# A change to a kernel

A Trainium2 kernel in raw Bass. Each change is traced through the code before it is run; then its result is given, and at the end why.

## The inputs

From the reference program:

~~~python
D_MODEL = 1024
BATCH = 1
SEQ = 1024
DEPTH = 1
SB_HEADS = 16
SB_HEAD_DIM = 64
SB_WIDTH = SB_HEADS * SB_HEAD_DIM
SB_BLOCK = 128
GLA_HEADS = 4
GLA_KEY_WIDTH = D_MODEL // 2
GLA_VALUE_WIDTH = D_MODEL
GLA_DK = GLA_KEY_WIDTH // GLA_HEADS
GLA_DV = GLA_VALUE_WIDTH // GLA_HEADS
GLA_GATE_RANK = 16
GLA_GATE_TAU = 16.0
GLA_CHUNK = 64
D_FF = -(-8 * D_MODEL // (3 * 256)) * 256
RMS_EPS = 1e-6
IN_SIZES = (SB_WIDTH, SB_WIDTH, SB_WIDTH,
            GLA_KEY_WIDTH, GLA_KEY_WIDTH, GLA_VALUE_WIDTH, GLA_VALUE_WIDTH, GLA_GATE_RANK,
            D_MODEL, D_MODEL)
IN_WIDTH = sum(IN_SIZES)
kernel_name = "hybrid_stickbreak_gla_gated_block"
_drawn_inputs = setup_inputs
def setup_inputs(seed: int = 0) -> dict:
    key = jax.random.key(seed)
    ks = jax.random.split(key, 16)
    f32 = jnp.float32
    nrm = lambda k, shape, fan_in: jax.random.normal(k, shape, f32) * (fan_in ** -0.5)
    gain = lambda k, shape: 1.0 + 0.02 * jax.random.normal(k, shape, f32)
    return {
        "x": jax.random.normal(ks[0], (BATCH, SEQ, D_MODEL), f32),
        "norm1_g": gain(ks[1], (DEPTH, D_MODEL)),
        "w_in": nrm(ks[2], (DEPTH, D_MODEL, IN_WIDTH), D_MODEL),
        "sb_q_norm_g": gain(ks[3], (DEPTH, SB_HEAD_DIM)),
        "sb_k_norm_g": gain(ks[4], (DEPTH, SB_HEAD_DIM)),
        "gla_gate_w2": nrm(ks[5], (DEPTH, GLA_GATE_RANK, GLA_KEY_WIDTH), GLA_GATE_RANK),
        "gla_gate_b": 0.1 * jax.random.normal(ks[6], (DEPTH, GLA_KEY_WIDTH), f32),
        "gla_out_norm_g": gain(ks[7], (DEPTH, GLA_DV)),
        "w_branch_sb": nrm(ks[8], (DEPTH, SB_WIDTH, D_MODEL), SB_WIDTH),
        "w_branch_gla": nrm(ks[9], (DEPTH, GLA_VALUE_WIDTH, D_MODEL), GLA_VALUE_WIDTH),
        "w_out": nrm(ks[10], (DEPTH, D_MODEL, D_MODEL), D_MODEL),
        "norm2_g": gain(ks[11], (DEPTH, D_MODEL)),
        "w_ffn_gate": nrm(ks[12], (DEPTH, D_MODEL, D_FF), D_MODEL),
        "w_ffn_up": nrm(ks[13], (DEPTH, D_MODEL, D_FF), D_MODEL),
        "w_ffn_down": nrm(ks[14], (DEPTH, D_FF, D_MODEL), D_FF),
    }
def setup_inputs(seed=0):
    import zlib
    import numpy as np
    out = dict(_drawn_inputs(seed))
    spreads = {}
    factors = {'norm1_g': 3.243,
     'sb_q_norm_g': 22.578,
     'sb_k_norm_g': 29.11,
     'gla_gate_b': 3.792,
     'gla_out_norm_g': 8.0,
     'norm2_g': 11.349}
    for name, (base, spread) in spreads.items():
        noise = np.random.default_rng([zlib.crc32(name.encode()), seed]).standard_normal(out[name].shape)
        drawn = base * np.exp(spread * noise) if base else spread * noise
        out[name] = __import__('jax').numpy.asarray(drawn.astype(out[name].dtype))
    for name, factor in factors.items():
        out[name] = (out[name] * factor).astype(out[name].dtype)
    return out
~~~

## The kernel

This version passes the check below. Parts that the changes do not touch are left out, as marked.

~~~python
from contextlib import ExitStack
import numpy as np
import concourse.bass as bass
from concourse import mybir
F32 = mybir.dt.float32
F32R = mybir.dt.float32r
I32 = mybir.dt.int32
BF16 = mybir.dt.bfloat16
ALU = mybir.AluOpType
ACT = mybir.ActivationFunctionType
AX_X = mybir.AxisListType.X
ds = bass.ds
P = 128
S = 1024
D = 1024
KT = D // P
TT = S // P
HALF = 512
NH = S // HALF
EPS = 1e-6
SB_HEADS, SB_DH = 16, 64
# ... lines 22 to 26 left out
TAU = 16.0
# ... lines 28 to 31 left out
def need(eng, sem, value):
    if isinstance(value, int) and value <= 0:
        return
    eng.wait_ge(sem, value)
class Chain:
    def __init__(self, eng, sem):
        self.eng, self.sem, self.base, self.n = eng, sem, 0, 0
# ... lines 39 to 48 left out
class Weights:
    def __init__(self, nc, ctx, name, ring):
        self.nc, self.ring, self.base = nc, ring, 0
        sb = lambda n, dt: ctx.enter_context(nc.sbuf_tensor(f"{name}_{n}", [P, ring, D], dt))
        sem = lambda n: ctx.enter_context(nc.semaphore(f"{name}_{n}"))
        self.ones = ctx.enter_context(nc.sbuf_tensor(f"{name}_ones", [P, 64], F32))
# ... lines 55 to 58 left out
    def prime_pool(self, pool):
        self.nc.gpsimd.memset(self.ones[:], 1.0).then_inc(self.rounded, 1)
        pool.wait_ge(self.rounded, 1)
        pool.sem_inc(self.ready, self.ring)
# ... lines 63 to 72 left out
    def split(self, pool, lot, step, done=None):
# ... lines 74 to 79 left out
        self.nc.gpsimd.tensor_scalar(hi[:, 64:D], raw[:, 64:D], 1.0, 0.0, ALU.mult, ALU.add).then_inc(self.rounded, 1)
        pool.wait_ge(self.rounded, self.base + lot + step + 2)
        for at in (slice(0, D // 2), slice(D // 2, D)):
# ... lines 83 to 90 left out
def project_part(nc, acc, wt, xt, half, part, parts):
    (w_hi, w_lo), (x_hi, x_lo) = wt, xt
    steps = [(a, b, k) for a, b in ((w_hi, x_hi), (w_hi, x_lo), (w_lo, x_hi)) for k in range(KT)]
    per = len(steps) // parts
    ins = None
    for n in range(part * per, (part + 1) * per):
        a, b, k = steps[n]
        ins = nc.tensor.matmul(acc, a[:, k, :], b[:, k, half * HALF:(half + 1) * HALF],
                               start=(n == 0), stop=(n == len(steps) - 1))
    return ins
def constants(nc, ctx):
    sb = lambda n, shape, dt: ctx.enter_context(nc.sbuf_tensor(n, shape, dt))
    c = {
        "ident": sb("ident", [P, P], F32), "ident_b": sb("ident_b", [P, P], BF16),
# ... lines 105 to 128 left out
    for _ in range(3):
        rsqrt_newton(nc, chain, ms, y, u)
def norm_transposed(nc, c, name, src, x, g_all, ssq, gain, hT, W, following):
# ... lines 132 to 135 left out
    with ExitStack() as ctx:
        sb = lambda n, shape, dt=F32: ctx.enter_context(nc.sbuf_tensor(f"{name}_{n}", shape, dt))
        sem = lambda n: ctx.enter_context(nc.semaphore(f"{name}_{n}"))
# ... lines 139 to 141 left out
        bank = [ctx.enter_context(nc.psum_tensor(f"{name}_t{i}", [P, 4, P], F32)) for i in range(BANKS)]
# ... lines 143 to 147 left out
        t_done = sem("t_done")
# ... lines 149 to 153 left out
        with nc.Block() as block:
            @block.sync
            def _(sp):
# ... lines 157 to 163 left out
            def _(act):
# ... lines 165 to 170 left out
                def high(i):
                    for half in range(2):
                        act.wait_ge(t_done, 2 * i + half + 1)
                        nc.scalar.copy(block_of(h_hi, i, half), bank[(2 * i + half) % BANKS][:]).then_inc(hi_done, 1)
# ... lines 175 to 184 left out
            def _(pool):
# ... lines 186 to 190 left out
            def _(dve):
                chain = Chain(dve, dve_step)
                dve.sem_inc(lo_done, BANKS)
# ... lines 194 to 199 left out
                def scale(i):
# ... lines 201 to 204 left out
                def low(i):
                    for half in range(2):
                        dve.wait_ge(hi_done, 2 * i + half + 1)
                        nc.vector.tensor_tensor(block_of(h_lo, i, half), bank[(2 * i + half) % BANKS][:],
                                                block_of(h_hi, i, half), ALU.subtract).then_inc(lo_done, 1)
# ... lines 210 to 218 left out
            def _(pe):
                pe.wait_ge(const_made, CONSTANTS)
                for i in range(TT):
                    pe.wait_ge(xg_ready, i + 1)
                    for half in range(2):
# ... lines 224 to 227 left out
                            ins = nc.tensor.transpose(bank[u][:, q, :], xg[:, i, k * P:(k + 1) * P], c["ident"][:])
                        ins.then_inc(t_done, 1)
SLOTS = 32
SCORE_SLOT = [0, 1, 2, 3, 4, 5, 6, 7, 9, 11, 12, 13, 14, 15, 16, 17]
SCORE_STEPS = [(hh, tb) for hh in range(2) for tb in range(TT)]
WEIGHT_STEPS = [(hh, g, j) for hh in range(2) for g in range(NH) for j in range(4 * g + 4)]
WEIGHT_SLOT = list(range(6, 10)) + list(range(11, 31))
NSC, NWT = len(SCORE_STEPS), len(WEIGHT_STEPS)
# ... lines 236 to 247 left out
BRANCH_SLOT = 22
BRANCH_TILES = 6
BRANCH_RING = 3
# ... lines 251 to 257 stand in the diff
        ps = lambda n, shape: ctx.enter_context(nc.psum_tensor(f"sb_{n}", shape, F32))
        sem = lambda n: ctx.enter_context(nc.semaphore(f"sb_{n}"))
        qs = [sb(f"qs{e}", [P, S], F32R) for e in range(2)]
        kh = [sb(f"kh{e}", [P, S], F32R) for e in range(2)]
        kl = [sb(f"kl{e}", [P, S], F32R) for e in range(2)]
        k_new = sb("k_new", [P, S], F32)
        q_st = sb("q_st", [P, 2, S], F32R)
        k_st = sb("k_st", [P, 2, S], F32R)
        sq = sb("sq", [P, NH, HALF], F32)
        gains = sb("gains", [P, 2], F32)
        ms = sb("ms", [P, 2, TT * 2], F32)
# ... lines 269 to 279 stand in the diff
        o_low = sb("o_low", [SB_DH, HALF], F32)
        og = sb("og", [P, BRANCH_RING, S], F32)
        G = [ps(f"g{h}", [P, HALF]) for h in range(NH)]
        Z = [z0, ps("z1", [P, S])]
        T = ps("t", [P, HALF])
        O = ps("o", [P, HALF])
        g_loaded, gains_made = sem("g_loaded"), sem("gains_made")
        g_done = [sem(f"g_done{h}") for h in range(NH)]
        g_free = [sem(f"g_free{h}") for h in range(NH)]
        sq_ready = sem("sq_ready")
        k_rs_ready = sem("k_rs_ready")
        q_scale_ready = sem("q_scale_ready")
        q_high, k_high = sem("q_high"), sem("k_high")
        split_done = sem("split_done")
# ... lines 294 to 302 stand in the diff
        vt_done = sem("vt_done")
        v_high = sem("v_high")
        v_ready = sem("v_ready")
        av_done = sem("av_done")
        o_free = sem("o_free")
# ... lines 308 to 312 left out
        g_uses = lambda it: 7 + 7 * it
        t_uses = lambda it: NWT * it
        def rows_used(it, e, tb):
            before = WEIGHT_STEPS.index((0, tb // 4, tb)) + 1
            return t_uses(it) + before + (NWT if e == 1 else NWT // 2)
# ... lines 318 to 325 left out
        with nc.Block() as block:
            @block.sync
            def _(sp):
# ... lines 329 to 346 left out
                def send_gate(half, use, row):
                    sp.wait_ge(g_free[half], use + 2)
# ... lines 349 to 352 left out
                def send_o(it):
                    sp.wait_ge(o_free, 4 * it + 5)
                    sp.dma_start(osb_t[ds(it * P, P), :], ot[:]).then_inc(ot_out, 16)
# ... lines 356 to 382 left out
                sp.wait_ge(z_done, NSC * PAIRS)
# ... lines 384 to 391 left out
            @block.gpsimd
            def _(pool):
                W.split(pool, 0, 1)
# ... lines 395 to 409 stand in the diff
                    else:
                        splits = {0: (5, 0), 10: (6, 1), 19: (7, 3), 25: (8, 6)}
                    for s in range(SLOTS):
# ... lines 413 to 420 stand in the diff
                pe.sem_inc(av_done, 2)
                pe.sem_inc(t_done, NWT)
                def fill(it_units, step, eighth, use):
# ... lines 424 to 426 left out
                    if part == 0:
                        pe.wait_ge(g_free[half], use + 1)
# ... lines 429 to 431 left out
                def mean_squares(prep, x, half, use):
                    pe.wait_ge(sq_ready, 4 * prep + 2 * x + half + 1)
                    pe.wait_ge(g_free[half], use + 1)
# ... lines 435 to 438 left out
                def spread_k_rs(prep, half, use):
                    pe.wait_ge(k_rs_ready, prep + 1)
                    pe.wait_ge(g_free[half], use + 1)
                    for t in range(TT // 2):
                        ins = nc.tensor.transpose(G[half][:, t * P:(t + 1) * P], k_rs[:, half * (TT // 2) + t, :],
                                                  c["ident"][:])
                    ins.then_inc(g_done[half], 1)
# ... lines 446 to 452 stand in the diff
                        fill(0, step, eighth, (0, 2, 5)[step])
                    if step < 2:
                        for half in range(NH):
# ... lines 456 to 461 left out
                for eighth in range(8):
                    fill(0, 3, eighth, 6)
                def scores(it, n):
# ... lines 465 to 471 stand in the diff
                    q = qs[e][:, tb * P:(tb + 1) * P]
                    for a in range(0, width, HALF):
                        b = min(a + HALF, (width + 255) // 256 * 256)
                        nc.tensor.matmul(z[:, a:b], q, kh[e][:, a:b], start=True, stop=False)
                        nc.tensor.matmul(z[:, a:b], q, kl[e][:, a:b], start=False, stop=(b < width))
                    nc.tensor.matmul(z[:, width - P:width], c["ident_b"][:], c["not_before"][:],
                                     start=False, stop=True).then_inc(z_done, 1)
                def transposes(it, m, last):
                    e, g, j = WEIGHT_STEPS[m]
# ... lines 481 to 487 stand in the diff
                    for tb in range(first, 4 * g + 4):
                        ins = nc.tensor.transpose(bank[:, (tb - 4 * g) * P:(tb - 4 * g + 1) * P],
                                                  rows[g][:, tb - 4 * g, j * P:(j + 1) * P], c["ident"][:])
                    ins.then_inc(t_done, 1)
                def weigh(it, m):
                    e, g, j = WEIGHT_STEPS[m]
                    a = max(j - 4 * g, 0) * P
                    if j == 0:
                        pe.wait_ge(o_free, 4 * it + 2 * e + g + 1)
                    pe.wait_ge(lo_ready, t_uses(it) + m + 2)
# ... lines 498 to 504 left out
                        both()
                        nc.tensor.matmul(o, v[:, j, e, 0], lo, start=False, stop=False).then_inc(av_done, 1)
# ... lines 507 to 513 stand in the diff
                        at = slice(half * HALF, (half + 1) * HALF)
                        for n, (wp, xp) in enumerate(((0, 0), (0, 1), (1, 0))):
                            nc.tensor.matmul(Z[0][:, at], w[wp][:, k, :], hT[xp][:, k, at],
                                             start=(k == 0 and n == 0), stop=False)
                def body(it, last):
                    for s in range(SLOTS):
# ... lines 520 to 526 stand in the diff
                        if not last and s in MS_SLOT and s not in MS_AFTER:
                            squares(MS_SLOT.index(s))
                        if not last and s in SPREAD_SLOT and s not in SPREAD_AFTER:
                            spread(SPREAD_SLOT.index(s))
                        at = LAST_FILL.index(s) if last and s in LAST_FILL else s
# ... lines 532 to 538 stand in the diff
                        if not last and s in SPREAD_AFTER:
                            spread(SPREAD_SLOT.index(s))
                        if done is not None:
                            weigh(it, done)
                        if last and 0 <= s - BRANCH_SLOT < BRANCH_TILES:
# ... lines 544 to 556 stand in the diff
                    nc.scalar.activation(sq[:, half, :], G[half][:], ACT.Square, scale=SB_DH ** -0.5).then_inc(sq_ready, 1)
                def high_q(prep, half):
                    need(act, stacked, 16 * STACKS * prep)
                    nc.scalar.copy(q_st[:, 0, half * HALF:(half + 1) * HALF], G[half][:]).then_inc(q_high, 1)
                def high_k(prep, half, use):
                    act.wait_ge(g_free[half], use + 2)
# ... lines 563 to 571 stand in the diff
                        act.wait_ge(av_done, used)
                    nc.scalar.copy(v[:, 4 * part:4 * part + 4, :, 0, :], v_block(part)).then_inc(v_high, 1)
                def gate(n_done, half, use):
                    act.wait_ge(g_done[half], use + 1)
                    act.wait_ge(gs_out, 16 * (NH * n_done + 1))
                    nc.scalar.activation(sq[:, half, :], G[half][:], ACT.Sigmoid).then_inc(g_free[half], 1)
                for half in range(NH):
                    square(half, 0)
                for half in range(NH):
                    square(half, 2)
                    high_q(0, half)
# ... lines 583 to 589 stand in the diff
                    gate(0, half, 6)
                def sigmoids(it, n):
                    e, tb = SCORE_STEPS[n]
# ... lines 593 to 604 stand in the diff
                    act.wait_ge(t_done, t_uses(it) + m + 1 + NWT)
                    act.wait_ge(av_done, NWT * it + m + 1)
                    nc.scalar.copy(wt_hi[:, m % 2, a:HALF], weight_bank(m, last)[:, a:HALF]).then_inc(hi_ready, 1)
                def copy_o(it, e, g):
                    m = WEIGHT_STEPS.index((e, g, 4 * g + 3))
                    act.wait_ge(av_done, 2 + NWT * it + m + 1)
                    nc.scalar.copy(o_low[:], O[SB_DH:P, :]).then_inc(half_copied, 1)
                def branch_high(i):
                    act.wait_ge(og_in[i % BRANCH_RING], 16 * (i // BRANCH_RING + 1))
                    nc.scalar.copy(hT[0][:, i, :], og[:, i % BRANCH_RING, :]).then_inc(og_high, 1)
                def body(it, last):
                    for s in range(SLOTS):
# ... lines 617 to 621 left out
                        if not last:
                            if s in (4, 8):
                                if s == 4:
                                    act.wait_ge(gs_out, 16 * (NH * (it + 1) + 1))
                                square(s // 4 - 1, g_uses(it))
                            if s in (12, 16):
                                square(s // 4 - 3, g_uses(it) + 2)
                                high_q(it + 1, s // 4 - 3)
# ... lines 630 to 636 stand in the diff
                                gate(it + 1, 0, g_uses(it) + 6)
                        elif s - 1 in LAST_FILL[3::4]:
                            i = LAST_FILL[3::4].index(s - 1)
                            gate(PAIRS + i // 2, i % 2, g_uses(it) + i // 2)
# ... lines 641 to 644 left out
                    if not last:
                        high_v(it + 1, 1, NWT * (it + 1) + 2)
                        gate(it + 1, 1, g_uses(it) + 6)
                rounds(act, PAIRS, body)
# ... lines 649 to 658 stand in the diff
                def copy_k(prep, half, use):
                    dve.wait_ge(sq_ready, 4 * prep + half + 1)
                    nc.vector.tensor_copy(k_new[:, half * HALF:(half + 1) * HALF], G[half][:]
                                          ).then_inc(g_free[half], 1)
                def low_q(prep, half):
                    dve.wait_ge(q_high, NH * prep + half + 1)
                    at = slice(half * HALF, (half + 1) * HALF)
                    nc.vector.tensor_tensor(q_st[:, 1, at], G[half][:], q_st[:, 0, at], ALU.subtract
                                            ).then_inc(g_free[half], 1)
                def copy_ms(x, half, use):
                    dve.wait_ge(g_done[half], use + 1)
                    nc.vector.tensor_reduce(ms[:, x, TT * half:TT * (half + 1)],
                                            G[half][:].rearrange("p (h d) -> p h d", d=SB_DH), AX_X, ALU.add
                                            ).then_inc(g_free[half], 1)
                def k_root(prep, use, part):
                    if part == 0:
                        chain.enter(SB_CHAIN * prep)
                        for half in range(NH):
                            dve.wait_ge(g_free[half], use + 2)
                        chain.link(nc.vector.tensor_scalar(ms[:, 0, :], ms[:, 0, :], EPS, None, ALU.add))
                        rsqrt_guess(nc, chain, ms[:, 0, :], rms[:, 0, :])
                    rsqrt_newton(nc, chain, ms[:, 0, :], rms[:, 0, :], tmp[:])
                def repeat_k_rs():
                    nc.vector.tensor_copy(k_rs[:].rearrange("p t (e d) -> p (t e) d", e=2),
                                          rms[:, 0, :, None].to_broadcast([P, TT * 2, SB_DH])).then_inc(k_rs_ready, 1)
                def q_root(use):
                    for half in range(NH):
# ... lines 686 to 695 stand in the diff
                    at = slice(half * HALF, (half + 1) * HALF)
                    nc.vector.scalar_tensor_tensor(k_new[:, at], k_new[:, at], gains[:, 0:1], G[half][:],
                                                   ALU.mult, ALU.mult).then_inc(g_free[half], 1)
                def low_k(prep, half):
                    dve.wait_ge(k_high, NH * prep + half + 1)
                    at = slice(half * HALF, (half + 1) * HALF)
                    nc.vector.tensor_tensor(k_st[:, 1, at], k_new[:, at], k_st[:, 0, at], ALU.subtract
                                            ).then_inc(split_done, 1)
                def sum_o(it, e, g):
                    dve.wait_ge(half_copied, 4 * it + 2 * e + g + 1)
# ... lines 706 to 713 stand in the diff
                    nc.vector.tensor_tensor(at[1], v_block(part), at[0], ALU.subtract).then_inc(v_ready, 1)
                for half in range(NH):
                    copy_k(0, half, 0)
# ... lines 717 to 724 left out
                    copy_ms(1, half, 3)
                for half in range(NH):
                    scale_k(half, 4)
# ... lines 728 to 741 stand in the diff
                    dve.wait_ge(hi_ready, t_uses(it) + m + 1)
                    nc.vector.tensor_tensor(wt_lo[:, m % 2, a:HALF], weight_bank(m, last)[:, a:HALF], wt_hi[:, m % 2, a:HALF],
                                            ALU.subtract).then_inc(lo_ready, 1)
                def branch_low(i):
                    dve.wait_ge(og_high, i + 1)
                    nc.vector.tensor_tensor(hT[1][:, i, :], og[:, i % BRANCH_RING, :], hT[0][:, i, :], ALU.subtract
                                            ).then_inc(og_low, 1)
                def body(it, last):
                    for s in range(SLOTS):
# ... lines 751 to 755 left out
                        if not last:
# ... lines 757 to 760 left out
                            if s in (11, 12, 13):
                                k_root(it + 1, g_uses(it) + 1, s - 11)
                            if s == 13:
                                repeat_k_rs()
                            if s in MS_SLOT:
                                i = MS_SLOT.index(s)
                                copy_ms(i // 2, i % 2, g_uses(it) + 2 * (i // 2) + 1)
                            if s in SCALE_SLOT:
# ... lines 769 to 774 stand in the diff
                                q_root(g_uses(it) + 3)
                        if done is not None and WEIGHT_STEPS[done][2] == 4 * WEIGHT_STEPS[done][1] + 3:
                            sum_o(it, *WEIGHT_STEPS[done][:2])
                        if last and 0 <= s - SPLIT_SLOT < KT:
# ... lines 779 to 784 stand in the diff
LEVELS = 8
GLA_UNITS = 6
GLA_TILES = GLA_UNITS * (GLA_HEADS + 1)
# ... lines 788 to 795 left out
def linear_attention(nc, c, hT, w_in, w2, gate_b, out_gain, ogla_t, gates_t, W, following, tail, tail_out):
    with ExitStack() as ctx:
        sb = lambda n, shape, dt=F32: ctx.enter_context(nc.sbuf_tensor(f"gla_{n}", shape, dt))
        ps = lambda n, shape: ctx.enter_context(nc.psum_tensor(f"gla_{n}", shape, F32))
        sem = lambda n: ctx.enter_context(nc.semaphore(f"gla_{n}"))
# ... lines 801 to 817 left out
        vt = sb("vt", [P, 2, S])
# ... lines 819 to 827 left out
        G = [ps(f"g{h}", [P, HALF]) for h in range(NH)]
        SC = ps("s", [P, LEVELS, P])
        O = [ps(f"o{b}", [P, HALF]) for b in range(2)]
# ... lines 831 to 839 left out
        g_free = [sem(f"g_free{h}") for h in range(NH)]
# ... lines 841 to 849 left out
        t_done, t_free = sem("t_done"), sem("t_free")
        o_done, o_free = sem("o_done"), sem("o_free")
# ... lines 852 to 857 left out
        g_uses = lambda it: 7 + (GLA_UNITS + 1) * it
# ... lines 859 to 865 left out
        with nc.Block() as block:
            @block.sync
            def _(sp):
# ... lines 869 to 898 left out
            def _(pool):
# ... lines 900 to 929 left out
            def _(pe):
                def fill(lot, step, eighth, use):
# ... lines 932 to 934 left out
                    if part == 0:
                        pe.wait_ge(g_free[half], use + 1)
# ... lines 937 to 939 left out
                def transpose_v(n, use):
# ... lines 941 to 944 left out
                        ins = nc.tensor.transpose(T[:, q * P:(q + 1) * P], vt[:, d, j * P:(j + 1) * P], c["ident"][:])
                    ins.then_inc(t_done, 1)
# ... lines 947 to 954 left out
                def next_logits(prep, half, use):
                    pe.wait_ge(w2_ready, prep + 1)
                    pe.wait_ge(g_free[half], use + 1)
                    at = slice(half * HALF, (half + 1) * HALF)
                    nc.tensor.matmul(G[half][:], w2_h[:], lr_st[:, at], start=True, stop=True).then_inc(g_done[half], 1)
                def low_rank():
                    pe.wait_ge(cleared, 3)
                    pe.wait_ge(lr_split, 2)
                    for half in range(NH):
                        pe.wait_ge(g_free[half], 2)
                        steps = [(part, k) for part in hT for k in range(KT)]
# ... lines 966 to 980 left out
                def scores(it, ch):
# ... lines 982 to 985 left out
                    nc.tensor.transpose(T[:, 0:P], k_out[:, at], c["ident"][:]).then_inc(t_done, 1)
# ... lines 987 to 991 left out
                def outputs(it, ch):
                    at, o = slice(ch * P, (ch + 1) * P), O[ch % 2][:, 0:GLA_DV]
                    pe.wait_ge(o_free, CHUNKS * it + ch + 1)
# ... lines 995 to 1004 left out
                def transpose_o(it, n):
# ... lines 1006 to 1012 left out
                    ins.then_inc(t_done, 1)
                def body(it, last):
                    for s in range(GLA_SLOTS):
# ... lines 1016 to 1021 left out
                        if not last:
                            if s in LOGIT_SLOT:
                                next_logits(it + 1, LOGIT_SLOT.index(s), g_uses(it) + 1)
                            if s in V_SLOT_GLA:
                                n = V_SLOT_GLA.index(s)
                                if n == 0:
                                    for half in range(NH):
                                        pe.wait_ge(g_free[half], use_of(it, 3) + 2)
# ... lines 1030 to 1034 left out
            def _(act):
                for sem_ in (o_free, o_free, ssq_ready):
                    act.sem_inc(sem_, 1)
                def copy_vt(d, half, use):
                    act.wait_ge(g_done[half], use + 1)
                    nc.scalar.copy(vt[:, d, half * HALF:(half + 1) * HALF], G[half][:]).then_inc(g_free[half], 1)
                def copy_r(d, half, use):
                    act.wait_ge(g_done[half], use + 1)
                    nc.scalar.copy(RT[:, d, half * HALF:(half + 1) * HALF], G[half][:]).then_inc(g_free[half], 1)
                def sigmoid_r(d):
                    nc.scalar.activation(vt[:, d, :], RT[:, d, :], ACT.Sigmoid).then_inc(r_sig, 1)
                def copy_v(n, use):
                    d, cg = n // 2, n % 2
                    act.wait_ge(t_done, use + 1)
                    nc.scalar.copy(V[:, 4 * cg:4 * cg + 4, d * P:(d + 1) * P],
                                   T[:].rearrange("p (j n) -> p j n", j=4)).then_inc(t_free, 1)
                def log_sigmoid(prep, use):
# ... lines 1052 to 1055 left out
                    nc.scalar.activation(e, e, ACT.Exp, scale=-1.0).then_inc(abs_ready, 1)
# ... lines 1057 to 1062 left out
                def next_exp(prep):
                    act.wait_ge(abs_ready, abs_uses(prep) + 2)
                    nc.scalar.activation(decay[:, 0, :], decay[:, 0, :], ACT.Exp, scale=-1.0).then_inc(abs_ready, 1)
# ... lines 1066 to 1068 left out
                def exponential(prep, task):
# ... lines 1070 to 1074 left out
                    nc.scalar.activation(e, C[:] if task == 0 else e, ACT.Exp,
                                         scale=1.0 / TAU).then_inc(e_ready, 1)
# ... lines 1077 to 1081 left out
                for half in range(NH):
                    at = slice(half * HALF, (half + 1) * HALF)
                    act.wait_ge(g_free[half], 3)
                    nc.scalar.copy(lr_st[0:LR, at], lr_t[:, at]).then_inc(lr_high, 1)
                    nc.scalar.copy(lr_st[64:64 + LR, at], lr_t[:, at]).then_inc(lr_stacked, 1)
# ... lines 1087 to 1100 left out
                def copy_kt(it, ch):
                    act.wait_ge(t_done, t_uses(it) + ch + 1)
                    nc.scalar.copy(kt[:, ch % 2, :], T[:, 0:P]).then_inc(t_free, 1)
                def copy_o(it, ch):
                    act.wait_ge(o_done, CHUNKS * it + ch + 1)
                    nc.scalar.copy(obuf[:, ch, :], O[ch % 2][:, 0:GLA_DV]).then_inc(o_free, 1)
                    act.wait_ge(o_free, CHUNKS * it + ch + 3)
# ... lines 1108 to 1110 left out
                def send_gate(n, half, use):
# ... lines 1112 to 1117 left out
                    nc.scalar.activation(dst[:, at], G[half][:], ACT.Sigmoid).then_inc(g_free[half], 1)
                    act.wait_ge(g_free[half], use + 2)
                    act.dma_start(gates_t[(10 + n) * P:(11 + n) * P, at], dst[:, at]).then_inc(out, 16)
                def body(it, last):
                    for s in range(GLA_SLOTS):
# ... lines 1123 to 1126 left out
                        if s in (1, 4):
                            if s == 1:
                                for half in range(NH):
                                    act.wait_ge(g_free[half], g_uses(it) + 1)
# ... lines 1131 to 1162 left out
            def _(dve):
                chain = Chain(dve, dve_step)
                for sem_ in (g_free[0], g_free[1], s_free, st_free):
                    dve.sem_inc(sem_, 1)
# ... lines 1167 to 1173 left out
                nc.vector.tensor_tensor(w2_st[64:P, :], w2_raw[64:P, :], w2_st[64:P, :], ALU.subtract).then_inc(w2_split, 1)
                dve.wait_ge(w2_split, 2)
                def stack_low_rank(half):
                    at = slice(half * HALF, (half + 1) * HALF)
                    dve.wait_ge(lr_half, half + 1)
                    nc.vector.tensor_tensor(lr_t[:, at], G[half][0:LR, :], lr_part[:, at], ALU.add).then_inc(g_free[half], 1)
                    dve.wait_ge(g_free[half], 3)
# ... lines 1181 to 1184 left out
                def copy_q(half, use):
                    dve.wait_ge(g_done[half], use + 1)
                    nc.vector.tensor_scalar(q_new[:, half * HALF:(half + 1) * HALF], G[half][:], GLA_DK ** -0.5,
                                            None, ALU.mult).then_inc(g_free[half], 1)
                def copy_k(half, use):
                    dve.wait_ge(g_done[half], use + 1)
                    nc.vector.tensor_copy(k_new[:, half * HALF:(half + 1) * HALF], G[half][:]
                                          ).then_inc(g_free[half], 1)
# ... lines 1193 to 1195 left out
                def cumulate(prep, use):
# ... lines 1197 to 1201 left out
                    nc.vector.tensor_scalar(e1, flat, gb_h[:], 0.0, ALU.add, ALU.min).then_inc(s_free, 1)
# ... lines 1203 to 1358 left out
    at = t % (TT // 2)
# ... lines 1360 to 1364 left out
def merge_and_project(nc, o_t, osb_out, gates_t, weights, w_out, x, y, y_in, gla_parts, gla_acc, W, merged, ssq, next_gain, gain_in,
# ... lines 1366 to 1371 left out
    with ExitStack() as ctx:
        sb = lambda n, shape, dt=F32: ctx.enter_context(nc.sbuf_tensor(f"mp_{n}", shape, dt))
        sem = lambda n: ctx.enter_context(nc.semaphore(f"mp_{n}"))
# ... lines 1375 to 1378 left out
        ps = lambda n: ctx.enter_context(nc.psum_tensor(f"mp_{n}", [P, HALF], F32))
# ... lines 1380 to 1397 left out
        def steps(eng, prologue, step):
# ... lines 1399 to 1403 left out
        with nc.Block() as block:
            @block.sync
            def _(sp):
# ... lines 1407 to 1438 left out
            def _(pool):
                def step(i, u, last):
# ... lines 1441 to 1443 left out
                    if last:
                        W.split(pool, 6 * i, 5 + 3 * u, (pe_done, base(j) + 2 * NH))
                        pool.wait_ge(gain_in, 16)
                        for t in range(POOL_WEIGHTED):
                            pool.wait_ge(out_free, tile_done(t))
                            rows, gain, dst = by_quarter(y[:, t, :]), by_quarter(gain_all[:]), xg_tile(xg, t)
# ... lines 1450 to 1454 left out
            def _(act):
# ... lines 1456 to 1471 left out
                def scale(t):
# ... lines 1473 to 1488 left out
            def _(dve):
# ... lines 1490 to 1526 left out
                def add(bank, o, done):
# ... lines 1528 to 1557 left out
            def _(pe):
# ... lines 1559 to 1580 left out
                def out_products(bank, o, b, n, start, stop):
                    hi, lo = W.hi[:, n % 2, :], W.lo[:, n % 2, :]
                    rows, cols = slice(o // NH * P, (o // NH + 1) * P), slice((o % NH) * HALF, (o % NH + 1) * HALF)
# ... lines 1584 to 1619 left out
def norm_and_feed_forward(nc, c, ssq, y, g_all, xg, work, raw_g, raw_in, w_gate, w_up, w_down, out):
# ... lines 1621 to 1632 left out
    G, U = 0, 1
    with ExitStack() as ctx:
        sb = lambda n, shape, dt=F32, stack=ctx: stack.enter_context(nc.sbuf_tensor(f"ff_{n}", shape, dt))
        sem = lambda n: ctx.enter_context(nc.semaphore(f"ff_{n}"))
# ... lines 1637 to 1659 left out
        ps = lambda n: ctx.enter_context(nc.psum_tensor(f"ff_{n}", [P, HALF], F32))
# ... lines 1661 to 1696 left out
        with nc.Block() as block:
            @block.sync
            def _(sp):
# ... lines 1700 to 1722 left out
            def _(pool):
# ... lines 1724 to 1793 left out
            def _(act):
                def scale(tile):
# ... lines 1796 to 1894 left out
            def _(dve):
# ... lines 1896 to 1976 left out
                def add(n, ch):
# ... lines 1978 to 2007 left out
            def _(pe):
                def flip(bank, tile, x):
                    for q in range(KH):
                        ins = nc.tensor.transpose(tr[bank][:, q, :], xg_tile(xg, tile)[:, x, q, :], c["ident"][:])
# ... lines 2012 to 2057 left out
                def down_block(ch):
                    for n, (nh, t) in enumerate(D_GROUPS):
# ... lines 2060 to 2066 left out
                        rows = slice(t % 4 * P, (t % 4 + 1) * P)
# ... lines 2068 to 2083 left out
def layer(nc, x, norm1_g, w_in, sb_q_norm_g, sb_k_norm_g, gla_gate_w2, gla_gate_b, gla_out_norm_g,
# ... lines 2085 to 2088 left out
    with ExitStack() as ctx:
        sb = lambda stack, n, shape, dt=F32: stack.enter_context(nc.sbuf_tensor(n, shape, dt))
# ... lines 2091 to 2098 left out
        with ExitStack() as branches:
            W = Weights(nc, branches, "w", 2)
            g_all = sb(branches, "g_all", [P, D])
            ot = g_all
            ot_out = branches.enter_context(nc.semaphore("sb_ot_out"))
            ot_read = branches.enter_context(nc.semaphore("gla_ot_read"))
            with ExitStack() as heads:
# ... lines 2106 to 2116 left out
                z0 = heads.enter_context(nc.psum_tensor("z0", [P, S], F32))
# ... lines 2118 to 2143 left out
~~~

## The check

Each version is built for the chip and then run in the instruction-level simulator with its race detector on. The run must end, and the outputs must be finite and agree with the reference within bounds. A version can fail by a data race, a semaphore race, a deadlock, NaN or inf, wrong values, a read of memory that it has not written, or a refusal by the build. The simulator fills memory that was never written with NaN and refuses most reads of bytes that still belong to an earlier tile.

## Change 1, to the kernel above

~~~diff
--- before.py
+++ after.py
@@ -251,7 +251,7 @@
 SPREAD_AFTER = [14, 18]
 SCALE_SLOT = [14, 19]
 HIGH_K_SLOT = [15, 20]
-SCORE_AFTER = 1
+SCORE_AFTER = (1, 5, 6, 7, 9, 14, 15, 16, 17)
 def stick_breaking(nc, c, hT, w_in, qk_gains, osb_t, gates_t, W, following, ot, ot_out, ot_read, ogla_t, z0, y, y_in):
     with ExitStack() as ctx:
         sb = lambda n, shape, dt: ctx.enter_context(nc.sbuf_tensor(f"sb_{n}", shape, dt))
@@ -269,11 +269,11 @@
         rms = sb("rms", [P, 2, TT * 2], F32)
         tmp = sb("tmp", [P, TT * 2], F32)
         k_rs = sb("k_rs", [P, TT, P], F32)
-        q_scale = sb("q_scale", [P, 2, TT * 2], F32)
-        vt = sb("vt", [P, S], F32)
+        q_scale = sb("q_scale", [P, TT * 2], F32)
+        vt = sb("vt", [P, S + 1], F32)
+        steps = k_rs[:].rearrange("p t c -> p (t c)")
+        ends = sb("ends", [SB_DH, 2, TT], F32)
         v = sb("v", [P, TT, 2, 2, SB_DH], F32R)
-        rest = sb("rest", [P, 2, S + 1], F32)
-        beta = sb("beta", [P, 2, S], F32)
         rows = [sb(f"rows{g}", [P, 4, HALF * (g + 1)], F32) for g in range(NH)]
         wt_hi = sb("wt_hi", [P, 2, HALF], F32R)
         wt_lo = sb("wt_lo", [P, 2, HALF], F32R)
@@ -294,9 +294,10 @@
         half_copied = sem("half_copied")
         stacked = sem("stacked")
         z_done = sem("z_done")
-        z_free = sem("z_free")
-        row_ready = sem("row_ready")
+        rest_ready = sem("rest_ready")
         scanned = sem("scanned")
+        vt_copied = sem("vt_copied")
+        ends_ready = sem("ends_ready")
         t_done = sem("t_done")
         hi_ready = sem("hi_ready")
         lo_ready = sem("lo_ready")
@@ -395,15 +396,6 @@
                 W.split(pool, 0, 2, (g_done[1], 1))
                 W.split(pool, 0, 3, (g_done[1], 3))
                 W.split(pool, 0, 4, (g_done[1], 6))
-                for _ in range(2):
-                    pool.sem_inc(row_ready, 1)
-                def weights(it, n):
-                    e, tb = SCORE_STEPS[n]
-                    width = (tb + 1) * P
-                    pool.wait_ge(scanned, NSC * it + n + 1)
-                    pool.wait_ge(t_done, rows_used(it, e, tb))
-                    nc.gpsimd.tensor_tensor(rows[tb // 4][:, tb % 4, 0:width], beta[:, n % 2, 0:width],
-                                            rest[:, n % 2, 1:width + 1], ALU.mult).then_inc(row_ready, 1)
                 def body(it, last):
                     if last:
                         splits = {0: (5, 0), LAST_FILL[7] + 2: (6, 1), LAST_FILL[15] + 2: (7, 2)}
@@ -413,8 +405,6 @@
                         if s in splits:
                             step, uses = splits[s]
                             W.split(pool, units(it), step, (g_done[1], g_uses(it) + uses))
-                        if s - 1 in SCORE_SLOT:
-                            weights(it, SCORE_SLOT.index(s - 1))
                 rounds(pool, PAIRS, body)
             @block.tensor
             def _(pe):
@@ -446,7 +436,7 @@
                 def transpose_v(part, copied):
                     pe.wait_ge(g_free[part], copied)
                     for j in range(4 * part, 4 * part + 4):
-                        ins = nc.tensor.transpose(Z[1][:, j * P:(j + 1) * P], vt[:, j * P:(j + 1) * P], c["ident"][:])
+                        ins = nc.tensor.transpose(Z[1][:, j * P:(j + 1) * P], steps[:, j * P:(j + 1) * P], c["ident"][:])
                     ins.then_inc(vt_done, 1)
                 for step in range(3):
                     for eighth in range(8):
@@ -465,7 +455,7 @@
                     e, tb = SCORE_STEPS[n]
                     if n == 0:
                         pe.wait_ge(stacked, 16 * STACKS * (it + 1))
-                    pe.wait_ge(z_free, NSC * it + n + 1)
+                    pe.wait_ge(scanned, NSC * it + n + 1)
                     if n == 1:
                         pe.wait_ge(v_ready, 2 * (it + 1))
                     z, width = Z[n % 2], (tb + 1) * P
@@ -481,7 +471,7 @@
                     bank = weight_bank(m, last)
                     first = max(j, 4 * g)
                     if j == 0:
-                        pe.wait_ge(row_ready, 2 + NSC * it + 8 * e + 4 * g + 4)
+                        pe.wait_ge(scanned, 2 + NSC * it + 8 * e + 4 * g + 4)
                     if last and m == TAIL_STEP:
                         pe.wait_ge(g_free[0], g_uses(it) + LAST_GATES + 1)
                     pe.wait_ge(lo_ready, t_uses(it) + m + (0 if last and m >= TAIL_STEP else 1))
@@ -507,7 +497,7 @@
                 def branch_tile(it, k):
                     if k == 0:
                         W.take(pe, units(it), 6)
-                        pe.wait_ge(z_free, 2 + NSC * it + NSC - 1)
+                        pe.wait_ge(scanned, 2 + NSC * it + NSC - 1)
                     pe.wait_ge(og_low, k + 1)
                     w = W.tile(6)
                     for half in range(NH):
@@ -520,7 +510,7 @@
                         m, done = step_in(s), step_in(s - 1)
                         if m is not None:
                             transposes(it, m, last)
-                        if s in SCORE_SLOT and s != SCORE_AFTER:
+                        if s in SCORE_SLOT and s not in SCORE_AFTER:
                             scores(it, SCORE_SLOT.index(s))
                         squares = lambda i: mean_squares(it + 1, i // 2, i % 2, g_uses(it) + 2 * (i // 2) + 1)
                         spread = lambda i: spread_k_rs(it + 1, i, g_uses(it) + 4)
@@ -532,7 +522,7 @@
                         u, eighth = slot_of_unit(at)
                         if s in LAST_FILL if last else u < 4:
                             fill(units(it), FIRST_UNITS + u, eighth, g_uses(it) + (u if last else (0, 2, 5, 6)[u]))
-                        if s == SCORE_AFTER:
+                        if s in SCORE_AFTER:
                             scores(it, SCORE_SLOT.index(s))
                         if not last and s in MS_AFTER:
                             squares(MS_SLOT.index(s))
@@ -544,13 +534,11 @@
                             branch_tile(it, s - BRANCH_SLOT)
                         if not last and s in V_SLOT:
                             if s == V_SLOT[0]:
-                                pe.wait_ge(z_free, NSC * (it + 1) + 2)
+                                pe.wait_ge(scanned, NSC * (it + 1) + 2)
                             transpose_v(V_SLOT.index(s), g_uses(it) + 7)
                 rounds(pe, PAIRS, body)
             @block.scalar
             def _(act):
-                for sem_ in (z_free, z_free):
-                    act.sem_inc(sem_, 1)
                 act.sem_inc(gs_out, 16)
                 def square(half, use):
                     act.wait_ge(g_done[half], use + 1)
@@ -563,9 +551,10 @@
                     need(act, stacked, 16 * STACKS * prep)
                     at = slice(half * HALF, (half + 1) * HALF)
                     nc.scalar.copy(k_st[:, 0, at], k_new[:, at]).then_inc(k_high, 1)
-                def copy_vt(half, use):
+                def copy_vt(prep, half, use):
                     act.wait_ge(g_done[half], use + 1)
-                    nc.scalar.copy(vt[:, half * HALF:(half + 1) * HALF], G[half][:]).then_inc(g_free[half], 1)
+                    need(act, ends_ready, 2 * prep)
+                    nc.scalar.copy(vt[:, 1 + half * HALF:1 + (half + 1) * HALF], G[half][:]).then_inc(vt_copied, 1)
                 def high_v(prep, part, used=None):
                     act.wait_ge(vt_done, 2 * prep + part + 1)
                     if used is not None:
@@ -583,7 +572,7 @@
                 for half in range(NH):
                     high_k(0, half, 4)
                 for half in range(NH):
-                    copy_vt(half, 5)
+                    copy_vt(0, half, 5)
                 for part in range(2):
                     high_v(0, part)
                 for half in range(NH):
@@ -593,12 +582,9 @@
                     if n == 0:
                         act.wait_ge(q_scale_ready, it + 1)
                     act.wait_ge(z_done, NSC * it + n + 1)
-                    act.wait_ge(row_ready, NSC * it + n + 1)
                     width = (tb + 1) * P
-                    scale = [q_scale[:, x, 2 * tb + e:2 * tb + e + 1] for x in range(2)]
-                    nc.scalar.activation(rest[:, n % 2, 0:width], Z[n % 2][:, 0:width], ACT.Sigmoid, scale=scale[0])
-                    nc.scalar.activation(beta[:, n % 2, 0:width], Z[n % 2][:, 0:width], ACT.Sigmoid,
-                                         scale=scale[1]).then_inc(z_free, 1)
+                    nc.scalar.activation(Z[n % 2][:, 0:width], Z[n % 2][:, 0:width], ACT.Sigmoid,
+                                         scale=q_scale[:, 2 * tb + e:2 * tb + e + 1]).then_inc(rest_ready, 1)
                 def wt_high(it, m, last):
                     e, g, j = WEIGHT_STEPS[m]
                     a = max(j - 4 * g, 0) * P
@@ -630,7 +616,7 @@
                             if s in HIGH_K_SLOT:
                                 high_k(it + 1, HIGH_K_SLOT.index(s), g_uses(it) + 4)
                             if s in (20, 24):
-                                copy_vt((s - 20) // 4, g_uses(it) + 5)
+                                copy_vt(it + 1, (s - 20) // 4, g_uses(it) + 5)
                             if s == V_SLOT[1] + 1:
                                 high_v(it + 1, 0, NWT * it + (NWT - 4) + 2)
                             if s == 28:
@@ -649,10 +635,10 @@
             @block.vector
             def _(dve):
                 chain = Chain(dve, dve_step)
-                for sem_ in (g_free[0], g_free[1], lo_ready, o_free):
+                for sem_ in (g_free[0], g_free[1], lo_ready, o_free, scanned, scanned):
                     dve.sem_inc(sem_, 1)
                 dve.sem_inc(ot_out, 16)
-                nc.vector.memset(rest[:], 1.0)
+                nc.vector.memset(vt[:, 0:1], 0.0).then_inc(vt_copied, 1)
                 dve.wait_ge(g_loaded, 64)
                 nc.vector.tensor_tensor(gains[:, 0:1], gains[:, 0:1], gains[:, 1:2], ALU.mult).then_inc(gains_made, 1)
                 dve.wait_ge(gains_made, 1)
@@ -686,10 +672,8 @@
                         dve.wait_ge(g_free[half], use + 2)
                     chain.link(nc.vector.tensor_scalar(ms[:, 1, :], ms[:, 1, :], EPS, None, ALU.add))
                     rsqrt(nc, chain, ms[:, 1, :], rms[:, 1, :], tmp[:])
-                    for x in range(2):
-                        ins = nc.vector.tensor_scalar(q_scale[:, x, :], rms[:, 1, :], (-1, 1)[x] * SB_DH ** -0.5,
-                                                      None, ALU.mult)
-                    ins.then_inc(q_scale_ready, 1)
+                    nc.vector.tensor_scalar(q_scale[:], rms[:, 1, :], -(SB_DH ** -0.5), None, ALU.mult
+                                            ).then_inc(q_scale_ready, 1)
                     assert chain.n == SB_CHAIN
                 def scale_k(half, use):
                     dve.wait_ge(g_done[half], use + 1)
@@ -706,8 +690,22 @@
                     if e == 0 and g == 0:
                         dve.wait_ge(ot_read, 16 * NH)
                         dve.wait_ge(ot_out, 16 * (it + 1))
-                    nc.vector.tensor_tensor(ot[e * SB_DH:(e + 1) * SB_DH, g * HALF:(g + 1) * HALF],
-                                            O[0:SB_DH, :], o_low[:], ALU.add).then_inc(o_free, 1)
+                    dve.wait_ge(ends_ready, 2 * (it + 1))
+                    for tb in range(4 * g, 4 * g + 4):
+                        at = slice((tb - 4 * g) * P, (tb - 4 * g + 1) * P)
+                        ins = nc.vector.scalar_tensor_tensor(ot[e * SB_DH:(e + 1) * SB_DH, tb * P:(tb + 1) * P],
+                                                             O[0:SB_DH, at], ends[:, e, tb:tb + 1], o_low[:, at],
+                                                             ALU.add, ALU.add)
+                    ins.then_inc(o_free, 1)
+                def differ(prep, half, use):
+                    dve.wait_ge(vt_copied, 1 + 2 * prep + half + 1)
+                    at = slice(half * HALF, (half + 1) * HALF)
+                    nc.vector.tensor_tensor(steps[:, at], vt[:, at], G[half][:], ALU.subtract
+                                            ).then_inc(g_free[half], 1)
+                def take_ends(prep):
+                    dve.wait_ge(o_free, 4 * prep + 1)
+                    for e in range(2):
+                        nc.vector.tensor_copy(ends[:, e, :], vt[e * SB_DH:(e + 1) * SB_DH, P::P]).then_inc(ends_ready, 1)
                 def low_v(prep, part):
                     dve.wait_ge(v_high, 2 * prep + part + 1)
                     at = [v[:, 4 * part:4 * part + 4, :, x, :] for x in range(2)]
@@ -728,14 +726,19 @@
                 for half in range(NH):
                     low_k(0, half)
                 q_root(3)
+                for half in range(NH):
+                    differ(0, half, 5)
+                take_ends(0)
                 for part in range(2):
                     low_v(0, part)
                 def row(it, n):
                     e, tb = SCORE_STEPS[n]
-                    width, b = (tb + 1) * P, n % 2
-                    dve.wait_ge(z_free, 2 + NSC * it + n + 1)
-                    back = rest[:, b, width - 1::-1] if width == S + 1 else rest[:, b, 0:width][:, ::-1]
-                    nc.vector.tensor_tensor_scan(back, back, back, 1.0, ALU.mult, ALU.bypass).then_inc(scanned, 1)
+                    width = (tb + 1) * P
+                    dve.wait_ge(rest_ready, NSC * it + n + 1)
+                    dve.wait_ge(t_done, rows_used(it, e, tb))
+                    nc.vector.tensor_tensor_scan(rows[tb // 4][:, tb % 4, 0:width][:, ::-1], Z[n % 2][:, 0:width][:, ::-1],
+                                                 W.ones[:, 0:1].to_broadcast([P, width]), 1.0, ALU.mult, ALU.bypass
+                                                 ).then_inc(scanned, 1)
                 def wt_low(it, m, last):
                     e, g, j = WEIGHT_STEPS[m]
                     a = max(j - 4 * g, 0) * P
@@ -769,6 +772,8 @@
                                 scale_k(SCALE_SLOT.index(s), g_uses(it) + 4)
                             if s in HIGH_K_SLOT:
                                 low_k(it + 1, HIGH_K_SLOT.index(s))
+                            if s in (20, 24):
+                                differ(it + 1, (s - 20) // 4, g_uses(it) + 5)
                             if s == V_SLOT[1] + 1:
                                 low_v(it + 1, 0)
                             if s == 29:
@@ -779,6 +784,7 @@
                             branch_low(s - SPLIT_SLOT)
                     if not last:
                         low_v(it + 1, 1)
+                        take_ends(it + 1)
                 rounds(dve, PAIRS, body)
 GLA_SLOTS = 48
 CHUNKS = S // P
~~~

### Trace

1. The diff, hunk by hunk.
- `SCORE_AFTER` becomes a tuple of nine slots.
- `q_scale` shrinks to [P,16] and `vt` grows to [P,1025]. `steps` is a [P,1024] view of `k_rs`, `ends` [64,2,8] is new, and `rest` and `beta` go.
- Semaphores `z_free` and `row_ready` go; `rest_ready`, `vt_copied` and `ends_ready` arrive.
- Pool `weights` goes, with its waits on `scanned` and `t_done`, and so does its call.
- `transpose_v` reads `steps`.
- PE `scores`, `transposes` and `branch_tile` wait on `scanned`.
- PE body: membership tests, and the V_SLOT wait moves to `scanned`.
- ACT `copy_vt` writes `vt` shifted by one and increments `vt_copied`; its calls gain `prep`.
- ACT `sigmoids`: one in-place activation on `Z[n % 2]`, with the `row_ready` wait dropped.
- DVE primes `scanned` twice, zeroes `vt[:, 0:1]` and writes one `q_scale`.
- `sum_o` adds `ends`; `differ` and `take_ends` are new.
- `row` scans from Z into `rows`; the new calls sit in the prologue, slots 20 and 24, and the body's end.

2. Is the algebra the same? Let R_s be the product of rest_j for j ≥ s, with R_W = 1.
- The old weight was beta_s·R_{s+1} = R_{s+1} − R_s.
- Summation by parts gives Σ R_s (v_{s−1} − v_s) + v_{W−1}, with v_{−1} = 0.
- `vt[:, s]` holds v_{s−1} and column 0 is zero, so `vt[:, at] - G[half]` is v_{s−1} − v_s.
- `vt[..., P::P]` takes columns 128 to 1024, eight values, which are v_127 to v_1023, that is v_{W−1} for tb = 0..7.
- The scale keeps the negative sign of the old `scale[0]`, so masked columns still give rest = 1.
The identity holds, and R lies in [0,1], so cancellation costs fp32-level error only.

3. `scanned` counts, primed to 2, with NSC = 16.
- `scores` waits `16·it + n + 1`, so scan n−2, the last reader of `Z[n % 2]`, is complete. For it=0, n=2 the value 3 means scan 0. For it=1, n=0 the value 17 means scan 14 of round 0.
- `transposes` at j=0 waits `2 + 8e + 4g + 4`: 6, 10, 14, 18, meaning scans 3, 7, 11, 15, the last rows of each group.
- `branch_tile` waits 2+15, scan 14, the last reader of `Z[0]`.
- `transpose_v` waits 16(it+1)+2, all scans, before writing `Z[1]`.
Each wait names the right producer.

4. Can two engines meet in a Z bank? The Trainium skill (PSUM — Partial Sum Buffer) states that two engines on one bank and quadrant collide, reads included. The chain is PE → `z_done` → ACT → `rest_ready` → DVE → `scanned` → PE, one owner at a time. The dropped `row_ready` wait guarded only `rest` and `beta`. The first matmul per bank has `start=True`, so the sigmoid values left there are overwritten. `q_root` rewrites `q_scale` in slot 29, after DVE waited for `rest_ready` of row 15.

5. The `rows` write-after-read. The scan carries the pool's old wait on `rows_used`, with NWT = 24 and `t_done` primed to 24. Row tb is read only for j ≤ tb because of `first = max(j, 4 * g)`.
- e=0, tb=0, it=0: wait 13, already met by the priming.
- e=0, tb=7, it=1: 24+12+12 = 48, the last transpose of round 0.
- e=1, tb=4: index 8, wait 33, transposes m=8.
The readers are covered on every trip.

6. Does that wait, now on DVE, close a cycle?
- Transposes m=8 sits in PE slot 15, and score n=12 sits in slot 14.
- Transposes m=8 waits `lo_ready` 9, which is `wt_low(7)` on DVE. So `wt_low(7)` must precede `row(12)` in DVE order, and likewise `wt_low(10)` must precede `row(15)`.
- The lines placing `row` and `wt_low` (751 to 755) are left out.
- On the printed PE side, `scores(14)` in slot 16 needs scan 12, hence m=8 of slot 15, which is earlier. `scores(15)` in slot 17 needs m=9 of slot 16. Transposes m=16 in slot 23 needs scan 15, hence m=11 of slot 18.
No printed line forms a cycle; this point stays open.

7. `vt_copied`: memset 1, then two per preparation.
- `differ(0,0)` waits 2 and `differ(0,1)` waits 3; for prep 1 the waits are 4 and 5.
- Could two ACT copies make 2 without the memset? `copy_vt(0,0)` waits `g_done` 6, which needs `g_free` increments from DVE instructions queued behind the memset. The PSUM page calls that queue strict FIFO.
- Half 0 reads columns 0..511, and half 1 reads 512..1023. Column 512 comes from copy 0, and wait 3 includes it. Copy 1 writes 513..1024, disjoint from what half 0 reads.
- `G[half]` passes from ACT to DVE through the same wait.
- The `g_free` increment moved from `copy_vt` to `differ`, still one per use, so `g_uses(it) + 7` in `transpose_v` means `steps` is written.

8. The `steps`/`k_rs` alias.
- `differ` half 0 overwrites `k_rs[:, 0:4]`, which `spread_k_rs` half 0 read. That read fills use 4 of `G[0]`; use 5 follows on PE, where matmuls complete in program order. The chain `g_done` → `copy_vt` → `vt_copied` then precedes the write. Half 1 is the same with t = 4..7.
- The earlier `repeat_k_rs` write is ordered by `k_rs_ready` into that chain.
- `repeat_k_rs` in slot 13 of the next round overwrites what `transpose_v` read. `low_v(it + 1, 1)` waited `v_high`, which followed `vt_done`.
Both directions are closed.

9. `ends`.
- `take_ends(0)` waits `o_free` 1, which is primed, and writes all [64,2,8].
- `take_ends(it + 1)` waits 4(it+1)+1. The last step m=23 is in slot 30, so its `sum_o` runs in slot 31, before this call, and the value is reached.
- `sum_o` waits `ends_ready` 2(it+1), a semaphore-ordered read-after-write on one engine.
- `copy_vt(prep)` waits 2·prep, so `take_ends(prep − 1)` and the `differ` calls queued before it have finished reading `vt`.
- The reads of `vt` by `take_ends` follow the `vt_copied` wait of `differ` half 1.

10. Slots 20 and 24. `differ` waits on ACT's `copy_vt` of the same slot, which needs PE's use-5 fill and an `ends_ready` value from the previous round. Neither depends on DVE work queued after `differ` in the printed lines.

11. Operands.
- The Trainium skill (VectorE: DVE Perf Modes) says the compiler refuses SBUF inputs with different start partitions. In `sum_o`, `ends[:, e, tb:tb+1]` and `o_low` both start at partition 0, and O is the only PSUM input.
- `differ` and the scan each have one PSUM tensor input, and the PSUM write by ACT is fp32.
- On a reversed PSUM read or a step-0 second input of a scan, the Trainium skill does not say.
- `W.ones` is written in `prime_pool` and waited on by the pool before its splits, which feed PE and then `rest_ready`.
- SBUF use falls by about 16 KiB per partition.

12. Forecast. No printed line yields a fault. Two points remain open, ranked by likelihood: a deadlock through the unseen DVE order in step 6, then a refusal of the scan's operands. The riskiest new access is `differ` writing over `k_rs`. It is closed by `dve.wait_ge(vt_copied, 1 + 2 * prep + half + 1)` behind `g_done`, and by the `v_high` wait in `low_v`. The version is expected to pass.

Verdict before the run: it passes the check (chance of passing: 66 in 100).

### Result

The version passed the check. It also gave the right result on a Trainium2 chip.

## Why change 1 passed

A near version failed with a data race:

~~~text
RaceCondition: Single-core race (core 0)
WRITE(sb_ends) without proper synchronization with prior op READ(sb_ends) which is DVE instruction #689, but this WRITE is only synchronized with DVE instructions through #688.
[cut]
~~~

From that version to this one:

~~~diff
--- before.py
+++ after.py
@@ -704,4 +704,5 @@
                                             ).then_inc(g_free[half], 1)
                 def take_ends(prep):
+                    dve.wait_ge(o_free, 4 * prep + 1)
                     for e in range(2):
                         nc.vector.tensor_copy(ends[:, e, :], vt[e * SB_DH:(e + 1) * SB_DH, P::P]).then_inc(ends_ready, 1)
@@ -783,6 +784,6 @@
                             branch_low(s - SPLIT_SLOT)
                     if not last:
+                        low_v(it + 1, 1)
                         take_ends(it + 1)
-                        low_v(it + 1, 1)
                 rounds(dve, PAIRS, body)
 GLA_SLOTS = 48
~~~

The tightest spot is the new `ends` tile, read and rewritten by DVE alone. In every round `sum_o` reads `ends[:, e, tb:tb + 1]` as a per-partition scalar, and in every round but the last `take_ends(it + 1)` overwrites `ends[:, e, :]` at the end of the body.

`dve.wait_ge(o_free, 4 * prep + 1)` orders the two. `o_free` is primed to 1, and each of a round's four `sum_o` calls adds 1 on its last instruction. For prep = 1 the wait of 5 therefore needs all four calls of round 0 to be complete.

The near version lacked that line (hunk 1) and called `take_ends` ahead of `low_v(it + 1, 1)` (hunk 2). Its message says WRITE(sb_ends) was synchronized with DVE instructions only through #688, while the read is #689. That read is likely in the last `sum_o`, since `sum_o` is the only printed reader of `ends`.

The rule comes from the message: a write on DVE needs a wait or an explicit drain behind an earlier DVE read of the same bytes. The Trainium skill (VectorE: DVE Perf Modes) measures the same-engine hazard for read-after-write; for write-after-read it does not say. No run of the reorder without the wait is shown. No chip run of the near version is shown.

The trace in hindsight. The forecast was right. Step 9 decided it by quoting the `o_free` wait of 4(it+1)+1, but checked only that the value is reached and never named the write-after-read it closes. Step 12 ranked the `k_rs` alias riskiest instead.

Step 11 is right in "SBUF use falls by about 16 KiB per partition": `rest` (8,200 bytes) and `beta` (8,192) go, and after the smaller changes the drop is 16,388 bytes, so the figure stands. 

Steps 6, 9 and 10 rested on left-out slot placement; steps 7 and 9 leaned on DVE queue order. The pass settles the deadlock doubt of step 6 and the scan operands of step 11.

To carry over. When a change adds a tile that one engine reads in a round and rewrites for the next, check that the rewrite stands behind an explicit drain or behind a wait for a semaphore value that needs the last read to be complete. Recount that value, priming included.
